# A change to a kernel

A Trainium2 kernel in Tile. Each change is traced through the code before it is run; then its result is given, and at the end why.

## The inputs

From the reference program:

~~~python
D_MODEL = 1024
BATCH = 1
SEQ = 256
DEPTH = 2
HEAD_DIM = 64
A_HEADS = 8
B_HEADS = 8
M_HEADS = 4
M_HEAD_DIM = 128
BRANCH_WIDTH = 512
N_BRANCH = 3
MOBA_BLOCK = 256
MOBA_TOPK = 3
IDX_HEADS = 8
IDX_DIM = 64
IDX_TOPK_MAX = 256
N_MEM = 256
ROPE_THETA = 500000.0
ROT_FRACTION = 4
Q_BLOCK = 128
RMS_EPS = 1e-6
IN_WIDTHS = (
    BRANCH_WIDTH, BRANCH_WIDTH, BRANCH_WIDTH, BRANCH_WIDTH,
    BRANCH_WIDTH, BRANCH_WIDTH, BRANCH_WIDTH, BRANCH_WIDTH,
    IDX_HEADS * IDX_DIM, IDX_DIM, IDX_HEADS,
    BRANCH_WIDTH, BRANCH_WIDTH,
    N_BRANCH * D_MODEL,
)
IN_COLS = sum(IN_WIDTHS)
GLA_HEADS = 4
GLA_WIDTH = GLA_HEADS * HEAD_DIM
GLA_GATE_RANK = 16
GLA_TAU = 16.0
GLA_CHUNK = 64
RWKV_HEADS = 4
RWKV_WIDTH = RWKV_HEADS * HEAD_DIM
RWKV_DECAY_RANK = 64
RWKV_ICLR_RANK = 64
RWKV_VRES_RANK = 32
RWKV_GATE_RANK = 160
RWKV_GN_EPS = 64e-5
NSA_HEADS = 8
NSA_KV_HEADS = 2
NSA_WIDTH = NSA_HEADS * HEAD_DIM
NSA_KV_WIDTH = NSA_KV_HEADS * HEAD_DIM
NSA_CMP_BLOCK = 32
def setup_inputs(seed=0):
    out = dict(first_inputs(seed))
    for name, value in second_inputs(seed + 1).items():
        if name != "x":
            out[name + "_2"] = value
    return out
def setup_inputs(seed=0):
    import zlib
    import numpy as np
    out = dict(_drawn_inputs(seed))
    spreads = {}
    factors = {'norm_g': 3.803,
     'mem_norm_g': 8.0,
     'final_g': 2.699,
     'gla_w_a2_2': 3.524,
     'gla_b_a_2': 8.0,
     'gla_ln_w_2': 7.358,
     'gla_ln_b_2': 8.0,
     'rwkv_mu_vres_2': 3.957,
     'rwkv_w2_2': 8.0,
     'rwkv_a0_2': 8.0,
     'rwkv_v0_2': 8.0,
     'rwkv_k_k_2': 40.163,
     'rwkv_k_a_2': 6.683,
     'rwkv_ln_w_2': 8.0,
     'rwkv_ln_b_2': 33.752,
     'nsa_pos_k_2': 64.0,
     'nsa_pos_v_2': 47.053}
    for name, (base, spread) in spreads.items():
        noise = np.random.default_rng([zlib.crc32(name.encode()), seed]).standard_normal(out[name].shape)
        drawn = base * np.exp(spread * noise) if base else spread * noise
        out[name] = jnp.asarray(drawn.astype(out[name].dtype))
    for name, factor in factors.items():
        out[name] = (out[name] * factor).astype(out[name].dtype)
    return out
~~~

## The kernel

This version passes the check below. Parts that the changes do not touch are left out, as marked.

~~~python
from contextlib import ExitStack, contextmanager
import numpy as np
import concourse.bass as bass
import concourse.tile as tile
from concourse import mybir
F32 = mybir.dt.float32
F32R = mybir.dt.float32r
BF16 = mybir.dt.bfloat16
AF = mybir.ActivationFunctionType
ALU = mybir.AluOpType
AX = mybir.AxisListType
PSUM = bass.MemoryType.PSUM
# ... lines 13 to 23 left out
def stream_plan():
    plan = []
    def proj(tag, get, k, cols):
        for u in range(0, k, 512):
            n = min(512, k - u)
            plan.append((f"{tag}.{u // 512}", n // 128 * cols,
                         lambda i, get=get, u=u, n=n: _lay(get(i)[u:u + n])))
# ... lines 31 to 50 left out
    gla, rw, nsa = 0, 1040, 2096
    for l in range(DEPTH):
# ... lines 53 to 63 left out
        qcols = [(nsa + 64 * h, nsa + 64 * h + 64) for h in HEADS]
        proj(f"n1{l}", cols(*qcols), D, 512)
        kv = lambda k: (nsa + 512 + 128 * k, nsa + 640 + 128 * k)
        proj(f"n2{l}", cols(kv(0), kv(2), kv(4), kv(1)), D, 512)
        def n3(i, l=l, kv=kv):
            w = i["w_in_2"][l]
            g = w[:, nsa + 1280:nsa + 1304].reshape(D, 8, 3)[:, HEADS].transpose(0, 2, 1).reshape(D, 24)
# ... lines 71 to 79 left out
        for u in range(4):
            plan.append((f"wo2{l}.{u}", 2048, lambda i, u=u, wo=wo: _lay(wo(i)[256 * u:256 * u + 256])))
# ... lines 82 to 124 left out
class Kern:
    def __init__(self, ctx, tc, ap):
# ... lines 127 to 133 left out
        self.pp, self.pr, self.pa, self.pg = (pool(n, b, space=PSUM) for n, b in (("pp", 2), ("pr", 2), ("pa", 3), ("pg", 1)))
# ... lines 135 to 137 left out
        for tt in range(2):
# ... lines 139 to 142 left out
        self.load_consts(self.cp, ("ident", "rope1"))
        self.ident = self.c["ident"]
        self.identb = self.cp.tile([128, 128], BF16, name="identb")
        nc.vector.tensor_copy(self.identb, self.ident)
        self.negb = self.cp.tile([128, 128], BF16, name="negb")
        nc.vector.tensor_scalar(self.negb, self.ident, NEG, None, op0=ALU.mult)
        self.causb = self.cp.tile([128, 128], BF16, name="causb")
        self.load_cast("causal", self.causb)
        self.mhalf = self.cp.tile([128, 16], F32, name="mhalf")
        nc.vector.memset(self.mhalf, -0.5)
        self.one = self.cp.tile([128, 1], F32, name="one")
        nc.vector.memset(self.one, 1.0)
        self.ln10 = self.cp.tile([128, 1], F32, name="ln10")
        nc.vector.memset(self.ln10, float(10 * np.log(2.0)))
    def load_consts(self, pool, names):
        for n in names:
            t = pool.tile(list(CONST[n].shape), mybir.dt.from_np(CONST[n].dtype), name="c_" + n)
            self.nc.scalar.dma_start(t, self.ap["c_" + n])
            self.c[n] = t
    def load_cast(self, n, dst):
        w = CONST[n].shape[1]
# ... lines 164 to 169 stand in the diff
        with ExitStack() as ctx:
            pool = lambda n, b, **k: ctx.enter_context(self.tc.tile_pool(name=n, bufs=b, **k))
            self.act = pool("act", 1)
            yield
    def u(self, name, *shape, dt=F32):
        tag = TAGS.get(name, name)
        if tag in BUFS0:
            return self.cp.tile([128] + list(shape or (512,)), dt, name=name, tag=tag, bufs=BUFS0[tag])
        return self.act.tile([128] + list(shape or (512,)), dt, name=name, tag=tag, bufs=self.bufs.get(tag, 1))
    def c3(self, name):
        return self.u(name, 2, 256)
    def bank(self, pool, *shape):
        return pool.tile([128] + list(shape or (512,)), F32, name="ps", tag="ps")
    def ps(self, *shape):
        return self.bank(self.pa, *shape)
    def psg(self, *shape):
        return self.bank(self.pg, *shape)
    def psr(self, *shape):
        return self.bank(self.pr, *shape)
# ... lines 189 to 195 stand in the diff
        self.nc.vector.scalar_tensor_tensor(out, a, s, b, op0=op0, op1=op1, **k)
    def unit(self, name, piece=1024, tag=None):
        nc = self.nc
        off, n = OFF[name]
        src = self.ap["stream"][off:off + 128 * n].rearrange("(p n) -> p n", p=128)
        parts = []
        piece = 512 if tag else piece
        for a in range(0, n, piece):
            b = min(n, a + piece)
            if tag:
                hi, lo = (self.act.tile([128, 512], F32R, name=w, tag=tag, bufs=self.bufs[tag]) for w in ("xhi", "xlo"))
            else:
                hi, lo = self.wh.tile([128, 1024], F32R, name="whi"), self.wl.tile([128, 1024], F32R, name="wlo")
            raw = self.wr.tile([128, 1024], F32, name="raw")[:, :b - a]
            nc.sync.dma_start(raw, src[:, a:b])
            nc.scalar.copy(hi[:, :b - a], raw)
            self.tt_(lo[:, :b - a], raw, hi[:, :b - a].bitcast(F32), ALU.subtract)
            parts.append((hi, lo))
        def cols(a, n):
            h, l = parts[a // piece]
            a %= piece
            return h[:, a:a + n], l[:, a:a + n]
        return cols
# ... lines 219 to 223 left out
    def next_pool(self):
        self.turn ^= 1
        return (self.pr, self.pp)[self.turn]
    def proj_tok(self, xT, tag, cols, done, pool, skew=False, then=None, hold=()):
        args = [(tag, cols, done, pool)] + ([then] if then else [])
        ps, ws = [], []
        for i, (tag, cols, _, pool) in enumerate(args):
            ps.append([self.bank(p) for p in (pool if isinstance(pool, tuple) else (pool, pool))])
            ws.append([self.unit(f"{tag}.{u}", 1024 // cols * cols, hold[u] if i and u < len(hold) else None) for u in range(2)])
        order = [(0, kc, tt) for kc in range(8) for tt in range(2)]
        m = 4 * len(hold)
        if skew:
            order = [(i, kc, tt) for tt in range(2) for i in range(len(args)) for kc in range(m if i else 8)]
        order += [(1, kc, tt) for kc in range(m, 8) for tt in range(2) if then]
        for i, kc, tt in order:
            _, cols, done, _ = args[i]
            self.mm3(ps[i][tt][:, :cols], xT.tok(kc, tt), ws[i][kc // 4](kc % 4 * cols, cols), kc == 0, kc == 7)
            if kc == 7:
                done(tt, ps[i][tt])
    def proj_feat(self, tag, xT, done, pool, kch=8):
        ps = [self.bank(p, 2, 256) for p in (pool if isinstance(pool, tuple) else (pool, pool))]
        ws = [self.unit(f"{tag}.{u}") for u in range(kch // 4)]
        for kc in range(kch):
            for c in range(4):
                self.mm3(ps[c // 2][:, c % 2, :], ws[kc // 4](kc % 4 * 512 + 128 * c, 128), xT.both(kc),
                         kc == 0 and c % 2 == 0, kc == kch - 1 and c % 2 == 1)
        for p in range(2):
            done(p, ps[p])
    def out_proj(self, tags, parts, ps, ws, first=0, n=None, skew=0):
        n = n or len(tags)
        def go(i, w, tt):
            h, lo = parts[i]
            sl = slice(128 * tt, 128 * tt + 128)
            for kk in range(2):
                for cg in range(2):
                    self.mm3(ps[tt][cg], (h[:, kk, sl], lo[:, kk, sl]), w(1024 * kk + 512 * cg, 512),
                             first + i + kk == 0, first + i == n - 1 and kk == 1)
        w = [ws[i] if i in ws else self.unit(t) for i, t in enumerate(tags)]
        m = len(tags) - skew
        order = [(i, tt) for i in range(m) for tt in range(2)] + [(i, tt) for tt in range(2) for i in range(m, len(tags))]
        for i, tt in order:
            go(i, w[i], tt)
    def split(self, src, h, l, scale=1.0):
        nc = self.nc
        if scale == 1.0:
            nc.scalar.copy(h, src)
            self.tt_(l, src, h.bitcast(F32), ALU.subtract)
        else:
            nc.scalar.activation(h, src, AF.Copy, scale=scale)
            self.stt(l, src, scale, h.bitcast(F32), ALU.mult, ALU.subtract)
    def transposed(self, ps, srcs):
        pt = ps(4, 128)
        for j, s in enumerate(srcs):
            self.nc.tensor.transpose(pt[:, j], s, self.ident)
        return pt[:, :len(srcs)]
    def transp(self, src, dst, tt):
        pt = self.transposed(self.psg, [src[:, 128 * j:128 * j + 128] for j in range(4)])
        self.nc.scalar.copy(dst[:, :, 128 * tt:128 * tt + 128], pt)
    def bcast(self, ap_row):
        t = [self.u("row") for cg in range(2)]
        for cg in range(2):
            self.nc.scalar.dma_start(t[cg], ap_row[512 * cg:512 * cg + 512].partition_broadcast(128))
        return t
    def rms(self, xs, g, xT, ps=None, out=None):
        nc = self.nc
        for tt in range(2):
# ... lines 290 to 292 left out
            for cg in range(2):
                cs = slice(512 * cg, 512 * cg + 512)
                if ps is not None:
                    self.tt_(x[:, cs], ps[tt][cg], x[:, cs], ALU.add)
                nc.scalar.activation(xT.h[cg][:, :, 128 * tt:128 * tt + 128], x[:, cs].rearrange("p (c s) -> p c s", c=4), AF.Square,
                                     accum_out=ss[:, cg:cg + 1])
# ... lines 299 to 303 left out
            for cg in range(2):
                cs = slice(512 * cg, 512 * cg + 512)
                self.stt(o[:, cs], x[:, cs], rs, g[cg], ALU.mult, ALU.mult)
                if xT is not None:
                    xT.put(o[:, cs], cg, tt)
    def deep_norm(self, x, ps, w, b, xT=None, out=None, pool=None):
        nc = self.nc
        for tt in range(2):
            t = [self.u("dn") for cg in range(2)]
            st = self.sm.tile([128, 2, 6], F32, name="dn_s")
            for cg in range(2):
                cs = slice(512 * cg, 512 * cg + 512)
                self.stt(t[cg], x[tt][:, cs], ALPHA, ps[tt][cg], ALU.mult, ALU.add)
                nc.vector.bn_stats(out=st[:, cg], in_=t[cg])
# ... lines 318 to 321 left out
            for cg in range(2):
                self.stt(t[cg], t[cg], mv[:, 0:1], w[cg], ALU.subtract, ALU.mult)
            for cg in range(2):
                cs = slice(512 * cg, 512 * cg + 512)
                self.stt(x[tt][:, cs], t[cg], mv[:, 3:4], b[cg], ALU.mult, ALU.add)
                if xT is not None:
                    xT.put(x[tt][:, cs], cg, tt, ps=pool)
# ... lines 329 to 342 left out
    def rope_proj(self, tag, hT, name, skew=False):
# ... lines 344 to 348 left out
        self.proj_tok(hT, tag, 512, done, self.next_pool(), skew)
        return dst
    def tok_proj(self, wtag, xT, name, done=None):
# ... lines 352 to 357 left out
        self.proj_tok(xT, wtag, 512, d, self.next_pool())
        return dst
    def silu2(self, dst, ps):
        t = self.u("tg")
        self.nc.scalar.activation(t, ps, AF.Tanh, scale=0.5)
        self.stt(dst, t, 1.0, ps, ALU.add, ALU.mult)
    def softmax_pv(self, sv, heads, nk, scale, vt, o, ocol, den, first, last):
# ... lines 365 to 369 left out
        nc.vector.tensor_scalar(nb[:, :nh], mx[:, :nh], -scale, None, op0=ALU.mult)
        p = self.u("pexp")
        p3 = p.rearrange("p (h k) -> p h k", h=nh)
        for i, h in enumerate(heads):
            nc.scalar.activation(p3[:, i], sv[:, i], AF.Exp, bias=nb[:, i:i + 1], scale=scale,
                                 accum_out=den[:, h:h + 1])
        pt = self.transposed(self.ps, [p[:, 128 * j:128 * j + 128] for j in range(nh * nk)])
        ps = self.u("ptsb", 4, 128)
        nc.vector.tensor_copy(ps, pt)
        for i, h in enumerate(heads):
            for k in range(nk):
                nc.tensor.matmul(o[:, ocol(h)], ps[:, i * nk + k, :], vt(k, h),
                                 start=first and i == 0 and k == 0, stop=last and i == nh - 1 and k == nk - 1)
    def causal_attn(self, qT, kT, v, tt, o, den, mask=None):
# ... lines 384 to 390 left out
        for gi, heads in enumerate(groups):
            s3 = self.ps(hs, 128 * nk)
            for i, h in enumerate(heads):
                pr = slice(64 * (h % 2), 64 * (h % 2) + 64)
                nc.tensor.matmul(s3[:, i], qT[pr, h // 2], kT(pr, h, 128 * nk),
# ... lines 396 to 401 left out
            self.softmax_pv(s3, heads, nk, 0.125, v, o, lambda h: slice(64 * h, 64 * h + 64), den,
                            gi == 0, gi == len(groups) - 1)
    def gate_out(self, o, den, g2, nh, ysT, tt):
# ... lines 405 to 411 left out
        ysT.put(y, 0, tt, 0.5)
    def index_mask(self, iqT, ikT, wi, tt):
# ... lines 414 to 419 left out
        for g in range(0, 8, 2 * hs):
            for par in range(2):
                s3 = self.ps(hs, n)
                pr = slice(64 * par, 64 * par + 64)
                for i in range(hs):
                    h = g + par + 2 * i
                    nc.tensor.matmul(s3[:, i], iqT[pr, h // 2, 128 * tt:128 * tt + 128], ikT[pr, :n],
                                     start=i == 0, stop=i == hs - 1)
                r = self.u("irel", hs, n)
                nc.scalar.activation(r, s3, AF.Relu, scale=0.125)
# ... lines 430 to 450 left out
    def mem_kv(self, l):
        nc = self.nc
        mem = []
        for tt in range(2):
# ... lines 455 to 457 left out
        mT = Feat(self, 8, "mT")
# ... lines 459 to 464 left out
    def attend(self, qT, kT, v, g2, ysT, masks):
        for tt in range(2):
            o = self.ps()
            den = self.sm.tile([128, 8], F32, name="den")
            self.causal_attn(qT[:, :, 128 * tt:128 * tt + 128], lambda pr, h, n: kT[pr, h // 2, :n], lambda k, h: v[k][:, 64 * h:64 * h + 64],
# ... lines 470 to 472 left out
        for tt in range(2):
# ... lines 474 to 483 left out
    def block1_layer(self, l, hT, mem):
# ... lines 485 to 489 left out
        def index_proj(half):
            def done(tt, ps):
# ... lines 492 to 499 left out
                pt = self.transposed(self.psg, [q[:, 128 * j:128 * j + 128] for j in range(2 + half)])
                nc.scalar.copy(iqT[:, 2 * half:2 * half + 2, sl], pt[:, :2])
                if half:
                    nc.scalar.copy(ikT[:, sl], pt[:, 2])
# ... lines 504 to 507 left out
        ys = [None] * 3
        def branch(n, masks):
            qT = self.rope_proj(f"{n}q{l}", hT, "qT")
            kT = self.rope_proj(f"{n}k{l}", hT, "kT")
            v = self.tok_proj(f"{n}v{l}", hT, "v")
            g2 = self.tok_proj(f"{n}g{l}", hT, "g", self.silu2)
            y = Feat(self, 4, "ys")
            self.attend(qT, kT, v, g2, y, masks)
            return y
        ys[0] = branch("a", None)
        ys[1] = branch("b", masks)
# ... lines 519 to 521 left out
        ys[2] = Feat(self, 4, "ys")
        self.attend_mem(mq, mk, mv, g2, ys[2])
        acc = [None] * 4
        for b in range(3):
            gts = []
            for gi in range(2):
                gt = [self.u("gt", 2, 256) for _ in range(2)]
                self.proj_feat(f"mix{l}.{b}.{gi}", hT, lambda p, ps, gt=gt: nc.scalar.activation(
                    gt[p], ps, AF.Tanh, scale=0.5), self.next_pool())
                gts.append(gt)
            for gi in range(2):
                def up(p, ps, gi=gi, b=b):
                    t = gts[gi][p]
                    self.stt(t, t, 1.0, ps, ALU.add, ALU.mult)
                    i = 2 * gi + p
# ... lines 537 to 540 left out
                self.proj_feat(f"br{l}.{b}.{gi}", ys[b], up, self.next_pool(), kch=4)
        ps = self.accs()
        parts = []
        for i in range(4):
            h, lo = self.u("mh", 2, 256, dt=F32R), self.u("ml", 2, 256, dt=F32R)
            self.split(acc[i], h, lo, 0.5)
            parts.append((h, lo))
        self.out_proj([f"wo{l}.{u}" for u in range(4)], parts, ps, {1: self.unit(f"wo{l}.1", tag="vg")}, skew=3)
        return ps
    def shifted(self, ps, mu, nu, out, np_=128):
        for c, o in enumerate(out):
            p = ps[:np_, c]
            self.nc.scalar.activation(o, p, AF.Copy, scale=nu[:, c:c + 1])
            self.stt(o[:, 1:256], p[:, 0:255], mu[:, c:c + 1], o[:, 1:256], ALU.mult, ALU.add)
    def rwkv_inputs(self, l, xT, P, hp):
        R = {n: self.c3("r_" + n) for n in "rkv"}
        wg = self.c3("r_wg")
        wa, g0 = wg[:, 0], wg[:, 1]
        tl = self.act.tile([128, 256], F32, name="r_tail")
        outs = {(1, 0): R["r"], (1, 1): R["k"], (2, 0): R["v"], (2, 1): wg}
        def done(g):
            def f(p, ps):
                m = 4 * (g - 1) + 2 * p
                self.shifted(ps, P[:, P_MU + m:P_MU + m + 2], hp[:, 10 + m:12 + m], [outs[g, p][:, 0], outs[g, p][:, 1]])
            return f
        self.proj_feat(f"r1{l}", xT, done(1), self.pp)
        self.proj_feat(f"r2{l}", xT, done(2), self.pr)
        ps = self.psr(2, 256)
        ws = [self.unit(f"r3{l}.{u}") for u in range(2)]
        for kc in range(8):
            self.mm3(ps[:80, 0], ws[kc // 4](80 * (kc % 4), 80), xT.both(kc), kc == 0, kc == 7)
        self.shifted(ps, P[:80, P_MU + 8:P_MU + 9], hp[:80, 18:19], [tl[:80]], 80)
        return R, wa, g0, tl
    def low_rank(self, psum, P, off, r0, r1, rhs):
        ps = psum(2, 256)
        for c in range(2):
            self.nc.tensor.matmul(ps[:, c], P[r0:r1, off + 128 * c:off + 128 * c + 128], rhs[r0:r1], start=c == 0, stop=c == 1)
        return ps
    def tanh_half(self, ps, hb):
        t = self.c3("th")
        for c in range(2):
            self.nc.scalar.activation(t[:, c], ps[:, c], AF.Tanh, bias=hb[:, c:c + 1], scale=0.5)
# ... lines 583 to 601 left out
    def rwkv(self, l, R, wa, g0, tl, P, hp, rows, out):
        nc = self.nc
        mm = nc.tensor.matmul
        r, k, v = R["r"], R["k"], R["v"]
        cst = self.c
        nc.scalar.activation(wa[0:64], wa[0:64], AF.Tanh)
        th = self.tanh_half(self.low_rank(self.psr, P, P_WA, 0, 64, wa), hp[:, 0:2])
# ... lines 609 to 623 left out
        nc.scalar.activation(en, cs, AF.Exp, scale=-1.0)
# ... lines 625 to 629 left out
        ta = self.tanh_half(self.low_rank(self.psr, P, P_WA, 64, 128, wa), hp[:, 2:4])
        if l:
            tv = self.tanh_half(self.low_rank(self.psr, P, P_TAIL, 32, 64, tl), hp[:, 4:6])
# ... lines 633 to 639 left out
        for c in range(2):
            nc.scalar.activation(sq[:, c], k[:, c], AF.Square, scale=P[:, P_KK + c:P_KK + c + 1])
        ss = self.psr(2, 256)
# ... lines 643 to 646 left out
        nc.scalar.activation(sg, sg, AF.Ln, scale=float(2.0 ** 20))
        rn = sg
        nc.scalar.activation(rn, sg, AF.Exp, scale=-0.5, bias=self.ln10)
        kn = self.c3("kn")
        for c in range(2):
            self.stt(kn[:, c], k[:, c], P[:, P_KK + c:P_KK + c + 1], rn[:, c], ALU.mult, ALU.mult)
        AR = [self.c3("r_AR") for _ in range(2)]
        ar4 = [a.rearrange("p a (c t) -> p a c t", c=2) for a in AR]
        for tt in range(2):
# ... lines 656 to 669 left out
        bp = self.psr(8)
        for tt in range(2):
            for c in range(2):
                o = 4 * tt + 2 * c
                mm(bp[:, o:o + 2], rk[:, c, 128 * tt:128 * tt + 128], P[:, P_RK + 2 * c:P_RK + 2 * c + 2],
# ... lines 675 to 683 left out
        def products(tt, nm, st):
            for j in range(2):
                pr = slice(64 * j, 64 * j + 64)
                ps = self.psr(2, 2, 128)
                for c in range(2):
                    mm(ps[:, c], st[pr, c, 128 * tt:128 * tt + 128], ar4[tt][pr, :, c, :], start=c == 0, stop=c == 1)
# ... lines 690 to 692 left out
        for tt in both:
            products(tt, "MB", Bt)
            LT.append(lambda h, m=M[tt]: m["MB", h % 2][:, h // 2, 0, :])
            ps = self.psr(4, 128)
# ... lines 697 to 701 left out
        for tt in both:
# ... lines 703 to 705 left out
            nc.scalar.copy(tm.rearrange("p a (c t) -> p (a c) t", c=2), self.transposed(self.psr, srcs))
# ... lines 707 to 710 left out
            pt = self.transposed(self.psr, [Pm[tt][:, h] for h in range(4)])
            Qm[tt] = self.u("r_Q", 4, 128)
            nc.scalar.copy(Qm[tt], pt)
        rest = list(both)
        rhs, yv = [], self.c3("r_yv")
        for q in range(1, 6):
            X = []
            for tt in both:
                ps = self.psr(4, 128)
# ... lines 720 to 723 left out
            if rest:
                t0 = rest.pop(0)
                products(t0, "MK", Kt)
                ps = self.psr(2, 4, 64)
# ... lines 728 to 737 left out
            for tt in both:
                if q < 5:
                    ps = self.psr(4, 128)
# ... lines 741 to 744 left out
            for tt in both:
                ps = self.psr(4, 128)
# ... lines 747 to 753 left out
        for tt in both:
# ... lines 755 to 757 left out
            ps = self.psr(4, 128)
# ... lines 759 to 761 left out
            pc = self.psr(4, 128)
# ... lines 763 to 771 left out
        pt = self.transposed(self.psr, [Kt[:, c, 0:128] for c in range(2)])
        kt = self.u("r_kt", 2, 128)
        nc.scalar.copy(kt, pt)
        kt = kt.rearrange("p c t -> p (c t)")
        ps = self.psr(2, 64)
        for h in range(4):
            j, c = hh(h)
            pr = slice(64 * j, 64 * j + 64)
            mm(ps[pr, c], tm[:, 1, 64 * h:64 * h + 64], WU[:, h, 0:64], start=c == 0, stop=False)
            mm(ps[pr, c], kt[:, 64 * h:64 * h + 64], V(h), start=False, stop=c == 1)
        Z = self.act.tile([128, 2, 2, 64], F32, name="r_Z")
        nc.gpsimd.memset(Z, 0.0)
        for j in range(2):
            pr = slice(64 * j, 64 * j + 64)
            self.tt_(Z[pr, :, j], ps[pr], G[pr, :, None].to_broadcast([64, 2, 64]), ALU.mult)
        nc.scalar.activation(g0, g0, AF.Tanh, scale=0.5)
        nc.vector.tensor_scalar(g0, g0, 1.0, None, op0=ALU.add)
        nc.scalar.activation(tl[0:32], tl[0:32], AF.Tanh, scale=0.5)
        nc.vector.tensor_scalar(tl[0:32], tl[0:32], 1.0, None, op0=ALU.add)
        gp = self.psr(2, 256)
        for tt in range(2):
            sl = slice(128 * tt, 128 * tt + 128)
            mm(gp[:, tt], g0[:, sl], P[:, P_G2:P_G2 + 256], start=tt == 0, stop=False)
            mm(gp[:, tt], tl[0:32, sl], P[0:32, P_TAIL:P_TAIL + 256], start=False, stop=tt == 1)
        g2 = self.c3("r_g2")
        nc.scalar.copy(g2, gp)
        y = self.c3("r_y")
        for tt in range(2):
            tm, M, WU, V = tiles[tt]
            if tt:
                pw = self.psr(2, 128)
                for h in range(4):
                    j, c = hh(h)
                    mm(pw[64 * j:64 * j + 64, c], WU[:, h, 64:128], M["MB", j][:, c, 1, :], start=c == 0, stop=c == 1)
                RW = self.u("r_RW", 2, 128)
                self.tt_(RW, pw, ar4[1][:, 1], ALU.add)
            yp = self.psr(4, 64)
            for h in range(4):
                j, c = hh(h)
                mm(yp[:, h], M["MB", j][:, c, 1, :], WU[:, h, 0:64], start=h == 0, stop=tt == 0 and h == 3)
            if tt:
                for c in range(2):
                    mm(yp[:, 2 * c:2 * c + 2], RW[:, c], Z[:, c], start=False, stop=c == 1)
            self.tt_(y[:, tt], yp.rearrange("p h d -> p (h d)"), yv[:, tt], ALU.add)
# ... lines 816 to 825 stand in the diff
    def gla_inputs(self, l, xT):
        nc = self.nc
        q, k = self.c3("g_q"), self.c3("g_k")
        def done(p, ps):
            if p == 0:
                nc.scalar.mul(q, ps, 0.125)
            else:
                nc.scalar.copy(k, ps)
        self.proj_feat(f"g1{l}", xT, done, self.pp)
        v, g2 = self.c3("g_v"), self.c3("g_g")
        def done2(tt, ps):
            nc.scalar.copy(v[:, tt], ps[:, 0:256])
            nc.scalar.activation(g2[:, tt], ps[:, 256:512], AF.Tanh, scale=0.5)
            self.stt(g2[:, tt], g2[:, tt], 1.0, ps[:, 256:512], ALU.add, ALU.mult)
        self.proj_tok(xT, f"g2{l}", 512, done2, self.pp)
        return q, k, v, g2
    def gla_decay(self, alr, P):
        nc = self.nc
        z = self.low_rank(self.psg, P, P_TAIL, 64, 80, alr)
        zb = self.c3("g_z")
        for c in range(2):
            nc.vector.tensor_scalar(zb[:, c], z[:, c], P[:, P_BA + c:P_BA + c + 1], None, op0=ALU.add)
        az = self.c3("g_az")
        nc.scalar.activation(az, zb, AF.Abs)
        nc.scalar.activation(az, az, AF.Exp, scale=-1.0)
        nc.scalar.activation(az, az, AF.Ln, bias=1.0)
        self.stt(zb, zb, 0.0, az, ALU.min, ALU.subtract)
        b = self.c3("g_b")
        for c in range(2):
            nc.vector.tensor_tensor_scan(b[:, c], self.one.to_broadcast([128, 256]), zb[:, c], 0.0, ALU.mult, ALU.add)
        return b
    def gla(self, ins, b, rows, out):
# ... lines 858 to 862 left out
        for j in range(2):
            pr = slice(64 * j, 64 * j + 64)
            ps = self.psg(2, 2, 128)
            for tt in range(2):
                sl = slice(128 * tt, 128 * tt + 128)
                for c in range(2):
                    mm(ps[:, tt, c], k[pr, c, sl], q[pr, c, sl], start=tt + c == 0, stop=tt + c == 2)
# ... lines 870 to 872 left out
        for lv in range(8):
# ... lines 874 to 880 left out
            nc.scalar.activation(E, E, AF.Exp, scale=1.0 / 16)
            self.tt_(view(E, 1), view(E, 1), view(q, 1), ALU.mult)
            self.tt_(view(E, 0), view(E, 0), view(k, 0), ALU.mult)
            for j in range(2):
                pr = slice(64 * j, 64 * j + 64)
                ps = self.psg(2, 2, 128)
                if m < 128:
                    for tt in range(2):
                        sl = slice(128 * tt, 128 * tt + 128)
                        for c in range(2):
                            mm(ps[:, tt, c], E[pr, c, sl], E[pr, c, sl], start=tt + c == 0, stop=tt + c == 2)
# ... lines 892 to 895 left out
                else:
                    for c in range(2):
                        mm(ps[:, 0, c], E[pr, c, 0:128], E[pr, c, 128:256], start=c == 0, stop=c == 1)
# ... lines 899 to 906 left out
        yn = self.head_norm(o, 1e-5, rows[0], "g_yn")
        self.tt_(out, yn, g2, ALU.mult)
# ... lines 909 to 919 left out
    def nsa_inputs(self, l, xT):
        nc = self.nc
        kT = {n: self.act.tile([128, 256], F32, name=f"n_k{n}") for n in "sw"}
        KX = {n: self.act.tile([128, 2, 128], F32, name=f"n_x{n}") for n in "kv"}
        vt = {n: [self.act.tile([128, 128], F32, name=f"n_v{n}{tt}") for tt in range(2)] for n in "sw"}
        gc = [self.sm.tile([128, 24], F32, name="n_gc") for tt in range(2)]
        def kdone(tt, ps):
# ... lines 927 to 929 left out
            pt = self.transposed(self.ps, [t[:, 128 + 128 * i:256 + 128 * i] for i in range(2)])
            for i, n in enumerate("sw"):
                nc.scalar.copy(kT[n][:, 128 * tt:128 * tt + 128], pt[:, i])
# ... lines 933 to 936 left out
            pt = self.transposed(self.ps, [dup[:, i].rearrange("p a d -> p (a d)") for i in range(4)])
            for i, n in enumerate("kv"):
                for par in range(2):
                    pr = slice(64 * par, 64 * par + 64)
                    nc.scalar.copy(KX[n][pr, :, 64 * tt:64 * tt + 64],
                                   pt[pr, 2 * i:2 * i + 2].rearrange("p g (u two) -> p g u two", two=2)[:, :, :, par])
        def vdone(tt, ps):
            for i, n in enumerate("sw"):
                nc.scalar.copy(vt[n][tt], ps[:, 128 * i:128 * i + 128])
            nc.scalar.activation(gc[tt], ps[:, 256:280], AF.Tanh, scale=0.5)
            nc.vector.tensor_scalar(gc[tt], gc[tt], 1.0, 0.5, op0=ALU.add, op1=ALU.mult)
        qT = [self.u("n_qT", 4, 128) for tt in range(2)]
        def qdone(tt, ps):
            t = self.u("n_q")
            self.rope2(tt, ps, 8, t)
            nc.scalar.copy(qT[tt], self.transposed(self.ps, [t[:, 128 * j:128 * j + 128] for j in range(4)]))
        self.proj_tok(xT, f"n2{l}", 512, kdone, self.pp, True, (f"n1{l}", 512, qdone, self.pr), ("R", "R"))
        self.proj_tok(xT, f"n3{l}", 280, vdone, self.pp)
        return qT, kT, KX, vt, gc
    def nsa_compress(self, l, KX, P):
# ... lines 957 to 959 left out
        for n, po in (("k", P_POSK), ("v", P_POSV)):
            X = self.u("n_X", 16, 2, 15)
            kx = KX[n]
            src = bass.AP(tensor=kx.tensor, offset=kx.offset, ap=[kx.ap[0], [1, 16], [128, 2], [8, 15]])
            self.tt_(X, src, P[:, po:po + 16, None, None].to_broadcast([128, 16, 2, 15]), ALU.add)
# ... lines 965 to 968 left out
            for c in range(16):
                if c % 4 == 0:
                    w = self.unit(f"c{n}{l}.{c // 4}")
# ... lines 972 to 976 left out
            nc.scalar.activation(x2, x2, AF.Tanh, scale=float(np.sqrt(2 / np.pi)))
            self.stt(x2, x2, 1.0, ps, ALU.add, ALU.mult)
            pt = self.ps(2, 32)
            for hc in range(2):
                nc.tensor.transpose(pt[:, hc, :30], x2[:, 128 * hc:128 * hc + 128], self.ident[:30, :30])
            hd = self.act.tile([128, 2, 2, 16], F32, name=f"n_hid{n}")
            nc.gpsimd.memset(hd, 0.0)
            nc.scalar.copy(hd.rearrange("p a g b -> p (a g) b")[:, :, 0:15],
                           pt[:, :, :30].rearrange("p a (g b) -> p a g b", g=2))
            hid[n] = hd
        kc = self.act.tile([128, 2, 15], F32, name="n_kc")
        nc.gpsimd.memset(kc, 0.0)
        ps = self.ps(2, 16)
        for hc in range(2):
            mm(ps, P[:, P_W2K + 128 * hc:P_W2K + 128 * hc + 128], hid["k"][:, hc], start=hc == 0, stop=hc == 1)
        for g in range(2):
            pr = slice(64 * g, 64 * g + 64)
            nc.scalar.mul(kc[pr, g], ps[pr, g, 0:15], 0.5)
# ... lines 995 to 998 left out
        ps = self.ps(2, 64)
        for g in range(2):
            for hc in range(2):
                mm(ps[:, g], hv[:, hc, g], P[:, P_W2V + 128 * hc:P_W2V + 128 * hc + 64], start=g + hc == 0, stop=g + hc == 2)
        vc = []
        for g in range(2):
            bd = self.act.tile([128, 4, 64], F32, name=f"n_vc{g}")
            nc.gpsimd.memset(bd, 0.0)
            for j in range(4):
                pr = slice(32 * j, 32 * j + 32)
                nc.scalar.mul(bd[pr, j], ps[pr, g], 0.5)
            vc.append(bd)
        return kc, vc
    def nsa_direct(self, qT, kT, vt, gc, out):
        nc = self.nc
        h3 = lambda a: a.rearrange("p (h d) -> p h d", d=64)
        for tt in range(2):
            acc = out[tt]
            den = self.sm.tile([128, 2, 8], F32, name="n_den")
            cf = self.sm.tile([128, 2, 8], F32, name="n_cf")
            gate = gc[tt].rearrange("p (b h) -> p b h", b=3)
            for i, n in enumerate("sw"):
                o = self.ps()
                self.causal_attn(qT[tt], lambda pr, h, m: kT[n][pr, :m], lambda k, h: vt[n][k][:, 64 * (h % 2):64 * (h % 2) + 64],
                                 tt, o, den[:, i])
                nc.vector.reciprocal(cf[:, i], den[:, i])
                self.tt_(cf[:, i], cf[:, i], gate[:, 1 + i], ALU.mult)
                t = acc if i == 0 else self.u("n_t")
                self.tt_(h3(t), h3(o), cf[:, i, :, None].to_broadcast([128, 8, 64]), ALU.mult)
                if i:
                    self.tt_(acc, acc, t, ALU.add)
    def nsa_compressed(self, qT, gc, kc, vc, out):
        nc = self.nc
        mm = nc.tensor.matmul
        cst = self.c
        for tt in range(2):
            acc = out[tt]
            den = self.sm.tile([128, 8], F32, name="n_cden")
            cf = self.sm.tile([128, 8], F32, name="n_ccf")
            gate = gc[tt].rearrange("p (b h) -> p b h", b=3)
            ps = self.ps(4, 2, 15)
            for j in range(4):
                mm(ps[:, j], qT[tt][:, j], kc, start=j == 0, stop=j == 3)
            s = self.u("n_s", 8, 15)
            ok = lambda nm: cst[nm][:, None, 15 * tt:15 * tt + 15]
            self.tt_(s, ps.rearrange("p j g b -> p (j g) b"), ok("cmpneg").to_broadcast([128, 8, 15]), ALU.add)
            mx = self.sm.tile([128, 8], F32, name="n_mx")
            nc.vector.tensor_reduce(out=mx, in_=s, axis=AX.X, op=ALU.max)
            self.tt_(s, s, mx[:, :, None].to_broadcast([128, 8, 15]), ALU.subtract)
            nc.scalar.activation(s, s, AF.Exp, scale=0.125)
            nc.vector.tensor_reduce(out=den, in_=s, axis=AX.X, op=ALU.add)
            nc.vector.reciprocal(cf, den)
            self.tt_(cf, cf, gate[:, 0], ALU.mult)
            pc = self.u("n_pc", 2, 4, 32)
            nc.gpsimd.memset(pc, 0.0)
            for g in range(2):
                self.tt_(pc[:, g, :, 0:15], s.rearrange("p (j g) b -> p g j b", g=2)[:, g], ok("cmpok").to_broadcast([128, 4, 15]), ALU.mult)
            pt = self.transposed(self.ps, [pc[:, g].rearrange("p j b -> p (j b)") for g in range(2)])
            pT = self.u("n_pT", 2, 128)
            nc.scalar.copy(pT, pt)
            oc = self.ps(2, 4, 64)
            for g in range(2):
                mm(oc[:, g], pT[:, g], vc[g], start=g == 0, stop=g == 1)
            t = self.u("n_t", 4, 2, 64)
            c3 = cf.rearrange("p (j g) -> p g j", g=2)
            for g in range(2):
                self.tt_(t[:, :, g], oc[:, g], c3[:, g, :, None].to_broadcast([128, 4, 64]), ALU.mult)
            self.tt_(acc, acc, t.rearrange("p j g d -> p (j g d)"), ALU.add)
    def block2_layer(self, l, xT):
        nc = self.nc
        P = self.act.tile([128, P_N], F32, name="P2")
        nc.scalar.dma_start(P, self.ap["p2"][l])
        rows = []
        for n in range(2):
            rows.append(self.c3("rows2"))
            nc.scalar.dma_start(rows[n], self.ap["rows2"][l, 512 * n:512 * n + 512].partition_broadcast(128))
        hp = self.sm.tile([128, 19], F32, name="hp2")
        nc.gpsimd.tensor_scalar(hp[:, 10:19], P[:, P_MU:P_MU + 9], -1.0, 1.0, op0=ALU.mult, op1=ALU.add)
        nc.gpsimd.tensor_scalar(hp[:, 0:6], P[:, P_W0:P_W0 + 6], 0.5, None, op0=ALU.mult)
        nc.gpsimd.tensor_scalar(hp[:, 6:8], P[:, P_KA:P_KA + 2], 0.5, None, op0=ALU.mult)
        nc.gpsimd.tensor_scalar(hp[:, 8:10], hp[:, 6:8], -1.0, 1.0, op0=ALU.mult, op1=ALU.add)
        yr, yg = self.c3("yr"), self.c3("yg")
        yn = [self.u("yn") for tt in range(2)]
        qT, kT, KX, vt, gc = self.nsa_inputs(l, xT)
# ... lines 1083 to 1102 stand in the diff
        ps = self.accs()
        pools = ((self.pa, self.pa), (self.pa, self.pg))
        def act(gate, up):
            t = self.c3("f_t")
            nc.scalar.activation(t, gate, AF.Tanh, scale=0.5)
            self.stt(t, t, 1.0, gate, ALU.add, ALU.mult)
            self.tt_(t, t, up, ALU.mult)
            return t
        def feat(j):
            h, lo = self.u("f_h", 2, 256, dt=F32R), self.u("f_l", 2, 256, dt=F32R)
            pts = []
            def done(p, pt):
                pts.append(pt)
                if p:
                    self.split(act(*pts), h, lo, 0.5)
            self.proj_feat(f"gu{l}.{j}", xT, done, pools[j % 2])
            return h, lo
        def tok(*js):
            outs = [(self.u("f_h", 2, 256, dt=F32R), self.u("f_l", 2, 256, dt=F32R)) for j in js]
            def done(o):
                def f(tt, pt):
                    t = self.u("f_t")[:, :256]
                    nc.scalar.activation(t, pt[:, :256], AF.Tanh, scale=0.5)
                    self.stt(t, t, 1.0, pt[:, :256], ALU.add, ALU.mult)
                    self.tt_(t, t, pt[:, 256:], ALU.mult)
                    pt = self.transposed(self.pst, [t[:, 128 * c:128 * c + 128] for c in range(2)])
                    sl = slice(128 * tt, 128 * tt + 128)
                    self.split(pt, o[0][:, :, sl], o[1][:, :, sl], 0.5)
                return f
            a, b = [(f"gu{l}.{j}", 512, done(o), pool) for j, o, pool in zip(js, outs, pools)]
            self.proj_tok(xT, *a, True, b, ("R",))
            return outs
        parts = dict(enumerate(tok(0, 1)))
        for j in range(2, 11):
            if j == 9:
                held = [self.unit(f"dn{l}.{k}", tag=t) for k, t in ((8, "A"), (9, "R"))]
            parts[j] = feat(j)
            if j < 9:
                self.out_proj([f"dn{l}.{j - 2}"], [parts.pop(j - 2)], ps, {}, j - 2, 11)
        js = sorted(parts)
        self.out_proj([f"dn{l}.{j}" for j in js], [parts[j] for j in js], ps, dict(enumerate(held, 1)), js[0], 11, 3)
        return ps
    def run(self, out, stop=None):
        nc = self.nc
        x = self.x
        with self.block(BUFS1):
            mem = self.mem_kv(0)
            ps = None
            for l in range(DEPTH):
                hT = Feat(self, 8, "hT")
# ... lines 1153 to 1156 left out
        with self.block(BUFS2):
# ... lines 1158 to 1163 left out
            xT = Feat(self, 8, "xT")
            self.rms(x, self.bcast(self.ap["final_g"]), xT, ps, x)
# ... lines 1166 to 1169 left out
            for l in range(DEPTH):
                ln = [self.bcast(self.ap[n + "_2"][l]) for n in ("ln1_w", "ln1_b")]
                ps = self.block2_layer(l, xT)
                xT = Feat(self, 8, "xT")
                self.deep_norm(x, ps, *ln, xT, pool=self.pst)
                ln = [self.bcast(self.ap[n + "_2"][l]) for n in ("ln2_w", "ln2_b")]
                ps = self.ffn(l, xT)
                last = l == DEPTH - 1
                xT = None if last else Feat(self, 8, "xT")
                self.deep_norm(x, ps, *ln, xT, out if last else None)
class Feat:
    def __init__(self, kern, n, name):
        self.k = kern
        self.h = [kern.u(name + "h", 4, 256, dt=F32R) for _ in range(n // 4)]
        self.l = [kern.u(name + "l", 4, 256, dt=F32R) for _ in range(n // 4)]
    def put(self, src, g, tt, scale=1.0, ps=None):
        pt = self.k.transposed(ps or self.k.ps, [src[:, 128 * j:128 * j + 128] for j in range(4)])
        sl = slice(128 * tt, 128 * tt + 128)
        self.k.split(pt, self.h[g][:, :, sl], self.l[g][:, :, sl], scale)
    def tok(self, kc, tt):
        sl = slice(128 * tt, 128 * tt + 128)
        return self.h[kc // 4][:, kc % 4, sl], self.l[kc // 4][:, kc % 4, sl]
    def both(self, kc):
        return self.h[kc // 4][:, kc % 4], self.l[kc // 4][:, kc % 4]
BUFS0 = dict(xT=4, row=4)
BUFS1 = dict(ys=6, xn=3, qk=4, mv=2, vg=8, rq=3, tg=2, A=9, ro1=4, ro2=4, iacc=2, iwork=2, imask=2, ik2=2)
BUFS2 = dict(R=19, A=8, L=6, G=6, yn=2, rows2=2, n_pc=2, n_s=2)
TAGS = {n: t for t, names in {
    "ys": "ysh ysl mTh mTl", "xn": "mem xn", "qk": "iqT qT kT mqT", "vg": "v g gt",
    "A": "pexp ptsb yb irel mh ml n_X n_Xh n_Xl n_x2 n_hv n_t n_pT ro n_k n_dup n_q",
    "L": "g_z g_az g_b g_S g_off g_E g_yn g_ynx g_ynq dn",
    "xT": "xTh xTl hTh hTl", "G": "g_q g_k g_v g_g n_qT",
# ... lines 1202 to 1207 stand in the diff
    0, 9, 11, 13, 15, 17, 19, 21, 25, 41, 57, 313, 569, 825, 1081)
P_N = 1337
def params2(i, l):
    p = np.zeros((128, P_N), np.float32)
    def put(o, v):
        p[:, o:o + v.size // 128] = v.reshape(-1, 128).T
    mu = i["rwkv_mu_2"][l]
    put(P_MU, mu[:1024])
    p[0:32, P_MU + 8] = mu[1024:1056]
    if l:
        p[32:64, P_MU + 8] = i["rwkv_mu_vres_2"][l - 1]
        put(P_V0, i["rwkv_v0_2"][l - 1])
        p[32:64, P_TAIL:P_TAIL + 256] = i["rwkv_v2_2"][l - 1]
    put(P_W0, i["rwkv_w0_2"][l])
    put(P_A0, i["rwkv_a0_2"][l])
    put(P_KK, i["rwkv_k_k_2"][l])
    put(P_KA, i["rwkv_k_a_2"][l])
    put(P_BA, i["gla_b_a_2"][l])
    rk = i["rwkv_r_k_2"][l]
    for c in range(2):
        for j in range(2):
            p[64 * j:64 * j + 64, P_RK + 2 * c + j] = rk[2 * c + j]
    for o, n in ((P_POSK, "k"), (P_POSV, "v")):
        put(o, i[f"nsa_pos_{n}_2"][l])
# ... lines 1232 to 1266 left out
~~~

## The check

Each version is built for the chip and then run in the instruction-level simulator with its race detector on. The run must end, and the outputs must be finite and agree with the reference within bounds. A version can fail by a data race, a semaphore race, a deadlock, NaN or inf, wrong values, a read of memory that it has not written, or a refusal by the build. The simulator fills memory that was never written with NaN and refuses most reads of bytes that still belong to an earlier tile. Tile gives a tile its slot at its first write; tiles of one tag take their slots in the order in which the code first writes them, while other ready work may be reordered; a deadlock over slots is found when the kernel is built.

## Change 1, to the kernel above

~~~diff
--- before.py
+++ after.py
@@ -164,6 +164,8 @@
         t = self.wr.tile([128, 1024], F32, name="raw")[:, :w]
         self.nc.scalar.dma_start(t, self.ap["c_" + n])
         self.nc.vector.tensor_copy(dst, t)
+    def sec(self, name):
+        return self.tc.high_priority(SEC.get(name, 0))
     @contextmanager
     def block(self, bufs):
         self.bufs = bufs
@@ -189,7 +191,7 @@
     def pst(self, *shape):
         return self.bank(self.next_pool(), *shape)
     def accs(self):
-        return [[self.bank(p) for p in (self.pp, self.pr)] for tt in range(2)]
+        return [[self.bank(p) for cg in range(2)] for p in (self.pp, self.pr)]
     def tt_(self, out, a, b, op):
         self.nc.vector.tensor_tensor(out=out, in0=a, in1=b, op=op)
     def stt(self, out, a, s, b, op0, op1, **k):
@@ -816,10 +818,10 @@
         yn = self.head_norm(y, 64e-5, rows[1], "r_yn")
         self.tt_(yn, yn, out, ALU.add)
         self.tt_(out, yn, g2, ALU.mult)
-    def out_feat(self, ys, scale):
+    def out_feat(self, ys, scale, ps=None):
         h, lo = self.u("oh", 2, 256, dt=F32R), self.u("ol", 2, 256, dt=F32R)
         for tt in range(2):
-            pt = self.transposed(self.ps, [ys[tt][:, 128 * c:128 * c + 128] for c in range(2)])
+            pt = self.transposed(ps or self.ps, [ys[tt][:, 128 * c:128 * c + 128] for c in range(2)])
             sl = slice(128 * tt, 128 * tt + 128)
             self.split(pt, h[:, :, sl], lo[:, :, sl], scale)
         return h, lo
@@ -1083,20 +1085,31 @@
         R, wa, g0, tl = self.rwkv_inputs(l, xT, P, hp)
         rwkv = self.rwkv(l, R, wa, g0, tl, P, hp, rows, yr)
         next(rwkv)
-        self.nsa_direct(qT, kT, vt, gc, yn)
-        gi = self.gla_inputs(l, xT)
-        kc, vc = self.nsa_compress(l, KX, P)
-        self.nsa_compressed(qT, gc, kc, vc, yn)
-        held = {1: self.unit(f"wo2{l}.2", tag="A")}
-        next(rwkv, None)
-        held[0] = self.unit(f"wo2{l}.1")
-        held[2] = self.unit(f"wo2{l}.3", tag="R")
-        b = self.gla_decay(tl, P)
-        self.gla(gi, b, rows, yg)
+        with self.sec("nsa"):
+            self.nsa_direct(qT, kT, vt, gc, yn)
+        with self.sec("gin"):
+            gi = self.gla_inputs(l, xT)
+        with self.sec("cmp"):
+            kc, vc = self.nsa_compress(l, KX, P)
+            self.nsa_compressed(qT, gc, kc, vc, yn)
+        with self.sec("ofn"):
+            parts = {n: self.out_feat([yn[tt][:, 256 * n:256 * n + 256] for tt in range(2)], 1.0) for n in range(2)}
+        with self.sec("h1"):
+            held = {0: self.unit(f"wo2{l}.2", tag="A")}
+        with self.sec("rwkv"):
+            next(rwkv, None)
+        with self.sec("h2"):
+            held[1] = self.unit(f"wo2{l}.3", tag="R")
+        with self.sec("ofr"):
+            parts[2] = self.out_feat([yr[:, 0], yr[:, 1]], 0.5, self.psr)
+        with self.sec("gla"):
+            b = self.gla_decay(tl, P)
+            self.gla(gi, b, rows, yg)
+        with self.sec("ofg"):
+            parts[3] = self.out_feat([yg[:, 0], yg[:, 1]], 0.5)
         ps = self.accs()
-        parts = [self.out_feat([yr[:, 0], yr[:, 1]], 0.5), self.out_feat([yn[0][:, 0:256], yn[1][:, 0:256]], 1.0),
-                 self.out_feat([yn[0][:, 256:512], yn[1][:, 256:512]], 1.0), self.out_feat([yg[:, 0], yg[:, 1]], 0.5)]
-        self.out_proj([f"wo2{l}.{u}" for u in (1, 2, 3, 0)], parts, ps, held, skew=3)
+        with self.sec("out"):
+            self.out_proj([f"wo2{l}.{u}" for u in (2, 3, 1, 0)], parts, ps, held, skew=4)
         return ps
     def ffn(self, l, xT):
         nc = self.nc
@@ -1202,6 +1215,7 @@
     "R": "r_r r_k r_v r_wg th ld cs ep en vd kk2 ssg kn r_AR r_B ke r_K r_tm r_M r_P r_Q r_X r_rhs r_yv r_WU r_co r_kt "
          "r_g2 r_y r_RW r_yn r_ynx r_ynq dsh f_h f_l f_t oh ol",
 }.items() for n in names.split()}
+SEC = dict()
 ALPHA = float((2 * DEPTH) ** 0.25)
 SMALL = ["x", "mem", "norm_g", "mem_norm_g", "final_g", "ln1_w_2", "ln1_b_2", "ln2_w_2", "ln2_b_2"]
 P_MU, P_W0, P_A0, P_V0, P_KK, P_KA, P_BA, P_RK, P_POSK, P_POSV, P_W2K, P_W2V, P_WA, P_G2, P_TAIL = (
~~~

### Trace

1. The diff, hunk by hunk.
- Hunk 1: adds `sec(name)`, returning `self.tc.high_priority(SEC.get(name, 0))`.
- Hunk 2: `accs` now gives `ps[0]` two banks of `pp` and `ps[1]` two banks of `pr`; before, `ps[tt][0]` came from `pp` and `ps[tt][1]` from `pr`. Both pools have 2 bufs.
- Hunk 3: `out_feat` takes an optional PSUM allocator `ps`.
- Hunk 4: `block2_layer` reordered. The `oh`/`ol` tiles (tag R, 19 slots) for `yn` are written before the second half of `rwkv`. `parts` becomes a dict. `held` keeps `wo2.2` (tag A, 8 slots) and `wo2.3` (tag R). `wo2.1` and `wo2.0` are loaded inside `out_proj` through `wh`, `wl`, `wr`. Order `(2, 3, 1, 0)`, `skew=4`.
- Hunk 5: `SEC = dict()`.

2. `sec`. `SEC` is empty, so every call is `high_priority(0)`. It writes no bytes and names no operand. The Trainium skill does not say what the argument does; no finding rests on it.

3. Pairing of weights and features. Before: tags `(1, 2, 3, 0)` against `yr`, `yn[0:256]`, `yn[256:512]`, `yg`. After: index 0 is `wo2.2` with `parts[0]` = `yn[:, 0:256]`; index 1 is `wo2.3` with `yn[:, 256:512]`; index 2 is `wo2.1` with `yr`; index 3 is `wo2.0` with `yg`. Scales 1.0, 1.0, 0.5, 0.5 follow their sources. `held[0]` is `wo2.2` and `held[1]` is `wo2.3`, which match `ws[i] if i in ws`. `h, lo = parts[i]` works on keys 0 to 3. The four products are the same four.

4. Is each source complete before its moved read? `yn` is written by `nsa_direct` (`t = acc if i == 0`) and finished by `self.tt_(acc, acc, t.rearrange(...), ALU.add)` in `nsa_compressed`, both traced before "ofn". `yr` is finished by `self.tt_(out, yn, g2, ALU.mult)` at the end of `rwkv`, reached by `next(rwkv, None)` before "ofr". `yg` is written by the last line of `gla` before "ofg". Every read follows its writer in the code.

5. Accumulation flags. `n = 4`, `m = 4 - 4 = 0`, so the order is (0,0), (1,0), (2,0), (3,0), (0,1), (1,1), (2,1), (3,1). The start flag `first + i + kk == 0` is true at i = 0, kk = 0 for each `cg`. The stop flag holds at i = 3, kk = 1. Each `ps[tt][cg]` is a whole [128, 512] fp32 tile, one 2 KiB bank, so the start for cg 1 clears no bits of cg 0. Each of the four banks gets one start, on its first write.

6. PSUM slots under the new `accs`. `ps[0][0]`, `ps[0][1]` need both `pp` slots; the last earlier users are in `gla_inputs`, evacuated by `done` and `done2` into tag G. `ps[1][*]` need both `pr` slots. "ofr" now draws two `self.psr(4, 128)` tiles; each is read by `split` into `oh`/`ol`, and neither read depends on `accs`. They are written before `accs` in the code, so `pr` drains first. The shape 4 × 128 fp32 is one bank; PE writes it, ScalarE and VectorE read it, all legal.

7. Does `deep_norm(..., pool=self.pst)` get a bank? For tt = 0 it reads `ps[0][0]` and `ps[0][1]` in `self.stt(t[cg], ...)`, which frees both `pp` slots. `xT.put` then alternates pools: one call takes `pr`, one takes `pp`. The `pr` tile stands behind `ps[1][0]` and `ps[1][1]` and needs one of them freed. That is done by the tt = 1 `stt`, which needs finished `ps[1]` and a "dn" slot. `ps[1]` depends only on `out_proj`. "dn" is tag L with 6 slots; four "dn" tiles fit once the `gla` tiles are dead. The tt = 1 `stt` comes later in the code than the tt = 0 `put`, but does not depend on it and belongs to another tag, so it may run as other ready work. The wait ends.

8. The same `accs` in `ffn`. `feat` uses `pa` and `pg`. In `tok`, `self.pst` transposes are first written before the first `out_proj` (after `feat(2)`), so they precede the accumulators in both pools. After `ffn`, `xT.put` with `pool` None uses `pa`. Block 1 ends with `rms` reading `ps[tt][cg]`; `xT.put(o[:, cs], cg, tt)` also uses `pa`. Indexing `[tt][cg]` has the same meaning everywhere.

9. Weight pools `wh`, `wl`. With `skew=4` all four weights stay live until the tt = 1 pass. Two units now come from `wh`/`wl`: 2048 columns in pieces of 1024, so 4 `whi` and 4 `wlo` tiles. Must all four be live at once? `wo2.1` is last read at (2,1), and `wo2.0` is first read at (3,0), earlier in the code. So in code order yes, 4 slots each. Before: order (0,0), (0,1), then (1..3, 0), (1..3, 1); `wo2.1` was released after (0,1) and `wo2.0` took 2 slots. That case shows only 2. The `bufs` of `wh` and `wl` are in lines left out.

10. Does printed code bound the size from below? In block 1, `skew=3` with index 1 held: `wo.2` and `wo.3` both come from `unit` without a tag, with order (1,0), (2,0), (3,0), (1,1), (2,1), (3,1). In code order that keeps 2 + 2 = 4 pieces live, and it builds. In `nsa_inputs`, `n2` with `skew` True holds two units of 4 × 512 columns, again 4 pieces, across both tt. So each pool likely has at least 4 slots, which equals the new need in code order. All earlier users (the last are `g2`, `ck`, `cv`) finish before `out_proj`.

11. Tag R, 19 slots. During the second half of `rwkv`: before, no `oh`/`ol` were live. Now `parts[0]` and `parts[1]` hold 4 slots until `out_proj`, leaving 15 for `rwkv`. Is that enough? From printed lines, in the q loop the live tiles are about `r_AR` 2, `r_tm` 2, `r_M` MB 4 and MK 4, and `r_P`, `r_Q`, `r_X`, `r_rhs`, `r_yv`, `r_K`, which is close to 19 if all overlap. The lifetimes, and the position of the `yield`, are in lines left out, so the peak cannot be formed. Step order also matters: R tiles are first written in code order, so second-half `rwkv` tiles follow "ofn". "ofn" needs only `yn`, `pa` and 4 R slots beside the first-half tiles, and does not depend on the second half. No cycle is shown by the printed lines.

12. Tag R after `rwkv`. `wo2.3` with a tag uses pieces of 512: 4 × (hi, lo) = 8 slots. Adding four parts × 2 = 8 gives 16 of 19, the same total as before. At "h2" the count is 4 + 8 = 12 plus the tail of `rwkv`, which releases without needing these tiles.

13. Tag A, 8 slots. `wo2.2` takes all 8 from "h1" until (0,1). Its position relative to `rwkv` and `gla` is unchanged, and "ofn", "ofr", "ofg" allocate only R and PSUM tiles. `n_t` and `n_pT` are released inside `nsa_compressed`. Pool sizes are unchanged, so no space grows.

14. Weighing. Values, flags, operand legality and write-before-read all close on printed lines. `wh`/`wl` likely close at 4 through the block 1 `out_proj` call. The riskiest new access is the early write of four `oh`/`ol` tiles in tag R, held across the second half of `rwkv`; a build-time slot deadlock there is possible but is not shown, and `R=19` in `BUFS2` with the 16-slot count is what bounds it in print. The `pr` wait in `deep_norm` ranks second and is closed by the independent tt = 1 `stt`. No fault is certain on any schedule. The forecast is a pass, with deadlock the most likely alternative.

Verdict before the run: it passes the check (chance of passing: 62 in 100).

### Result

The version deadlocked.

~~~text
DeadlockException: Deadlock detected!
Tile r_Z_13099 (needed by I-13100, InstMemset from kernel.py::785) is waiting for a slot of tag 'r_Z' (without tag= or offset=, a tile's tag is its name) of pool 'act' (bufs=1); all of that tag's slots are held by r_Z_8812.
Tile row_9296 (needed by I-9298, InstDMACopy from kernel.py::287) is waiting for a slot of tag 'row' (without tag= or offset=, a tile's tag is its name) of pool 'const' (bufs=4); all of that tag's slots are held by row_6882, row_6883, row_6886, row_6887.
Tile P2_11168 (needed by I-11169, InstDMACopy from kernel.py::1072) is waiting for a slot of tag 'P2' (without tag= or offset=, a tile's tag is its name) of pool 'act' (bufs=1); all of that tag's slots are held by P2_6890.
Tile rows2_11170 (needed by I-11171, InstDMACopy from kernel.py::1076) is waiting for a slot of tag 'rows2' (without tag= or offset=, a tile's tag is its name) of pool 'act' (bufs=2); all of that tag's slots are held by rows2_6892, rows2_6894.
Tile r_X_8531 (needed by I-8532, InstTensorTensor from kernel.py::196) is waiting for a slot of tag 'R' of pool 'act' (bufs=19); all of that tag's slots are held by oh_8404, oh_8416, ol_8405, ol_8417, r_AR_7593, r_AR_7594, r_K_7606, r_M_8455, r_M_8460, r_M_8473, r_M_8478, r_P_8468, r_P_8486, r_Q_8501, r_Q_8516, r_X_8524, r_tm_8488, r_tm_8503, r_wg_7246.
Tile ps_8538 (needed by I-8539, InstMatmult from kernel.py::691) is waiting for a slot of tag 'ps' (without tag= or offset=, a tile's tag is its name) of pool 'pr' (bufs=2); all of that tag's slots are held by ps_8526, ps_8533.
Tile raw_9322 (needed by I-9323, InstDMACopy from kernel.py::212) is waiting for a slot of tag 'raw' (without tag= or offset=, a tile's tag is its name) of pool 'raw' (bufs=5); all of that tag's slots are held by raw_8867, raw_8873, raw_8879, raw_8885, raw_9316.
[cut]
~~~

## Trying a fix

The message's R line says that r_X_8531 wants a slot of tag R while all 19 are held: oh 2, ol 2, r_AR 2, r_K 1, r_M 4, r_P 2, r_Q 2, r_X 1, r_tm 2, r_wg 1. The r_X belongs to the second half of `rwkv`. The change put the "ofn" line before `next(rwkv, None)`, so four `oh`/`ol` slots stay taken until `out_proj`. The tt = 1 matmuls that read them there need `pr` banks, first written after those of "ofr", which reads `yr`, which `rwkv` finishes last: a cycle. Trace step 11 counted 15 slots left but drew no fault. The pr line (ps_8538) likely follows; the list is cut. The repair can keep those four out of the recurrence. `R=23` needs unprinted space, so "ofn" moves behind "rwkv", still before `gla`.

~~~diff
--- before.py
+++ after.py
@@ -1093,10 +1093,10 @@
             kc, vc = self.nsa_compress(l, KX, P)
             self.nsa_compressed(qT, gc, kc, vc, yn)
-        with self.sec("ofn"):
-            parts = {n: self.out_feat([yn[tt][:, 256 * n:256 * n + 256] for tt in range(2)], 1.0) for n in range(2)}
         with self.sec("h1"):
             held = {0: self.unit(f"wo2{l}.2", tag="A")}
         with self.sec("rwkv"):
             next(rwkv, None)
+        with self.sec("ofn"):
+            parts = {n: self.out_feat([yn[tt][:, 256 * n:256 * n + 256] for tt in range(2)], 1.0) for n in range(2)}
         with self.sec("h2"):
             held[1] = self.unit(f"wo2{l}.3", tag="R")
~~~

Tiles of one tag are first written in code order, so every `rwkv` tile of tag R now precedes the long-lived ones, and the recurrence has 19 slots as in the passing kernel. Afterwards 4 + 8 + 2 + 2 = 16 are held. No pool grows. The remaining risk is a hidden wait: four slots of `wh` and `wl` in `out_proj`, or the `pr` bank in `deep_norm`. Both appear to close, so a pass is likely. Chance of passing: 83 in 100.

The patched version passed the check.

The pass confirms that the "ofn" tiles of tag R held across the second half of `rwkv` caused the deadlock; it measures no slot peak, and the patched version was not run on a chip. The patch cures the fault and keeps the rest of the change. It gives up writing the `oh`/`ol` tiles of `yn` ahead of that half's tiles of tag R. Tag xT, seemingly idle after `gla_inputs`, is another place for them.

## Why change 1 failed

The rule comes from the code and the message: tiles of a tag that must be live together must not exceed its `bufs`, and a slot whose release waits for later tiles of the same tag cannot serve them. In the kernel before the change every `out_feat` call came after `rwkv`, so no `oh` or `ol` tile held a slot of the tag inside its loop.

On a chip. The build stops while the instructions are being ordered, so no program exists and nothing reaches a chip.

The trace in hindsight. Step 11 reached the place and left it open. It found "leaving 15 for `rwkv`", estimated a need "close to 19 if all overlap", then closed with "No cycle is shown by the printed lines". It asked whether 15 is enough, gave no answer because the lifetimes are in lines left out, and tested only whether "ofn" waits on the second half. Its own list gives 12 (`r_AR` 2, `r_tm` 2, MB 4, MK 4) before `r_P`, `r_Q` and `r_X`.

Step 14 then used "the 16-slot count" of step 12 as the bound, but that count is for the time after `rwkv`. Its sentence "No fault is certain on any schedule" did not hold: the build found no order that ends. The `pr` wait of step 7 is not a fault of its own: the patched version keeps the new `accs` and passes.

To carry over. When a change lengthens the life of tiles, by an earlier first write or a later last read, subtract those tiles from the tag's `bufs` and count the peak of every stage now inside that lifetime. If the remainder is below a rough peak and the release of those tiles waits for that stage, forecast a slot deadlock; if their release does not wait for it, the stage only waits for the slots; a count for a later stage does not bound it.
